# A change to a kernel

A Trainium2 kernel in raw Bass. Each change is traced through the code before it is run; then its result is given, and at the end why.

## The inputs

From the reference program:

~~~python
D_MODEL = 1024
BATCH = 1
SEQ = 256
DEPTH = 1
D_MIX = D_MODEL
RWKV_WIDTH = D_MIX // 2
RWKV_HEAD_DIM = 64
RWKV_HEADS = RWKV_WIDTH // RWKV_HEAD_DIM
DECAY_LORA = 64
ICLR_LORA = 64
GATE_LORA = 128
GLA_V_WIDTH = D_MIX - RWKV_WIDTH
GLA_HEADS = 4
GLA_DV = GLA_V_WIDTH // GLA_HEADS
GLA_DK = GLA_DV // 2
GLA_K_WIDTH = GLA_HEADS * GLA_DK
GLA_GATE_LORA = 16
GLA_TAU = 16.0
GLA_CHUNK = 16
N_GROUPS = 4
EXPERTS_PER_GROUP = 8
N_EXPERTS = N_GROUPS * EXPERTS_PER_GROUP
TOP_K = 2
D_EXPERT = 512
MOE_BLOCK = 128
RMS_EPS = 1e-6
RWKV_GN_EPS = 64e-5
RWKV_SPLITS = (RWKV_WIDTH, RWKV_WIDTH, RWKV_WIDTH, DECAY_LORA, DECAY_LORA, ICLR_LORA, ICLR_LORA, GATE_LORA)
GLA_SPLITS = (GLA_K_WIDTH, GLA_K_WIDTH, GLA_V_WIDTH, GLA_GATE_LORA, GLA_GATE_LORA, GLA_V_WIDTH)
RWKV_COLS = sum(RWKV_SPLITS)
D_IN_PROJ = RWKV_COLS + sum(GLA_SPLITS)
DEPTH_2 = 2
N_EVEN = (DEPTH_2 + 1) // 2
N_ODD = DEPTH_2 // 2
Q_BLOCK = 128
EPS = 1e-6
SB_HEADS = 8
SB_HEAD_DIM = 64
MLA_HEADS = 8
def setup_inputs(seed=0):
    out = dict(first_inputs(seed))
    for name, value in second_inputs(seed + 1).items():
        if name != "x":
            out[name + "_2"] = value
    return out
def setup_inputs(seed=0):
    import zlib
    import numpy as np
    out = dict(_drawn_inputs(seed))
    spreads = {}
    factors = {'rw_ln_b': 4.122,
     'moe_b_coarse': 3.5,
     'moe_b_fine': 3.016,
     'att_q_latent_norm_2': 5.425,
     'att_kv_latent_norm_2': 3.754,
     'att_q_norm_2': 3.385,
     'att_k_norm_2': 4.162,
     'ssm_norm_2': 42.958,
     'ssm_a_re_2': 200.0,
     'dffn_norm_2': 5.68,
     'moe_norm_2': 4.348,
     'ssm_a_im_2': 2.9,
     'ssm_log_dt_2': 2.913,
     'ssm_b_re_2': 2.863,
     'ssm_b_im_2': 3.255,
     'ssm_c_re_2': 2.995,
     'ssm_c_im_2': 2.827}
    for name, (base, spread) in spreads.items():
        noise = np.random.default_rng([zlib.crc32(name.encode()), seed]).standard_normal(out[name].shape)
        drawn = base * np.exp(spread * noise) if base else spread * noise
        out[name] = jnp.asarray(drawn.astype(out[name].dtype))
    for name, factor in factors.items():
        out[name] = (out[name] * factor).astype(out[name].dtype)
    return out
~~~

## The kernel

This version passes the check below. Parts that the changes do not touch are left out, as marked.

~~~python
from contextlib import ExitStack
import numpy as np
import concourse.bass as bass
from concourse import mybir
F32 = mybir.dt.float32
ALU = mybir.AluOpType
ACT = mybir.ActivationFunctionType
AXX = mybir.AxisListType.X
P = 128
T = 256
TT = T // P
D = 1024
KT = D // P
# ... lines 14 to 33 left out
N_E1, F1 = 32, 512
N_E2, F2 = 8, 3584
FC = 512
NFC = F2 // FC
CAP = P
HALF = CAP // 2
QUART = CAP // 4
THIRDS = 3 * QUART
# ... lines 42 to 59 left out
def constants():
# ... lines 61 to 71 left out
    for l in range(1, NLEV + 1):
        b = 2 ** l
        lev.append((ri // b == ci // b) & (ri % b >= b // 2) & (ci % b < b // 2))
# ... lines 75 to 80 left out
    k["before"] = r < c
# ... lines 82 to 98 left out
class Ring:
    def __init__(self, banks, filled, emptied, stages):
        self.banks, self.filled, self.emptied = banks, filled, emptied
        self.at, n = {}, 0
        for name, count in stages:
# ... lines 104 to 112 left out
    def take(self, eng, n):
        eng.wait_ge(self.filled, n + 1)
        return self.bank(n)
    def landed(self, eng, n):
        eng.wait_ge(self.emptied, n + 1)
# ... lines 118 to 127 left out
def block_kernel(nc, a, out):
    ctx = ExitStack()
    with ctx:
        def sb(name, shape, dt=F32, stack=None):
            return (stack or ctx).enter_context(nc.sbuf_tensor(name, shape, dt))
# ... lines 133 to 139 left out
        hT = sb("hT", [P, KT, T])
# ... lines 141 to 149 left out
        def cst(name, i=0, n=None):
            o, m = C0[name]
            n = m if n is None else n
# ... lines 153 to 187 left out
        S = sb("S", [P, NCH, 4, HD], stack=rw)
# ... lines 189 to 208 left out
        flat0, flat2, flath = [x[:].rearrange("p a b -> p (a b)") for x in (slot[0], slot[2], hT)]
# ... lines 210 to 252 left out
        yT = hT[:, 0:4, :]
# ... lines 254 to 256 left out
        hcos = hT[:, 4:8, :].rearrange("p (m c) b -> p m c b", m=2)
# ... lines 258 to 261 left out
        ffn = ExitStack()
        sg = sb("sg", [P, 2, T], stack=ffn)
        hact = sb("hact", [P, 2, 4, T], stack=ffn)
        lg = sb("lg", [P, TT, 36], stack=ffn)
        lm = sb("lm", [P, TT, 32], stack=ffn)
        top = sb("top", [P, TT, 8], stack=ffn)
        wexp = sb("wexp", [P, TT, N_E1], stack=ffn)
        msk = sb("msk", [P, TT, N_E1], stack=ffn)
        rank = sb("rank", [P, TT, N_E1], stack=ffn)
        cnt = sb("cnt", [P, 3], stack=ffn)
        over = sb("over", [P, 1], mybir.dt.int32, stack=ffn)
        sel = sb("sel", [P, 2, TT, CAP], stack=ffn)
        selT = sb("selT", [CAP, T], stack=ffn)
        xgT = sb("xgT", [P, 2, KT, CAP], stack=ffn)
        sgx = sb("sgx", [CAP, FC], stack=ffn)
        hsb = sb("hsb", [CAP, FC], stack=ffn)
        hTs = sb("hTs", [P, 4, CAP], stack=ffn)
        yacc = sb("yacc", [CAP, D], stack=ffn)
        packed8 = ExitStack()
        xgh = sb("xgh", [P, 2, KT, HALF], stack=packed8)
        selh = sb("selh", [P, 2, TT, CAP], stack=packed8)
        selTh = sb("selTh", [CAP, T], stack=packed8)
        yacch = sb("yacch", [CAP, FC], stack=packed8)
        hTh = hTs[:, :, :].rearrange("p a b -> p (a b)")[:, 0:4 * HALF].rearrange("p (a b) -> p a b", a=4)
        rank_o = sb("rank_o", [P, TT, N_E2], stack=packed8)
        wexp_o = sb("wexp_o", [P, TT, N_E2], stack=packed8)
        cnt8 = sb("cnt8", [P, 4, N_E2], stack=packed8)
        hot = sb("hot", [P, 2, N_E2, N_E2], stack=packed8)
        lineup = sb("lineup", [P, N_E2], mybir.dt.int32, stack=packed8)
        packed8.close()
# ... lines 292 to 297 stand in the diff
        part = hact_[0:2 * QUART, 2 * FC:4 * FC].rearrange("p (a b) -> p a b", a=2)
        hq = sg[:, :, :].rearrange("p a b -> p (a b)")[0:QUART, :]
        ffn.close()
        first_in = sem("first_in")
        tables_in = sem("tables_in")
        rows_in = sem("rows_in")
        x_in = sem("x_in")
        lora_in = sem("lora_in")
        up_in = sem("up_in")
        ssm_in = sem("ssm_in")
# ... lines 308 to 359 left out
        down_read = sem("down_read")
# ... lines 361 to 381 left out
        V = Ring(psum[0:4], v_filled, v_emptied, [
# ... lines 383 to 386 left out
            + [("mixT", 2), ("ln2", 2), ("route1", 1), ("ln2b", 2), ("route1b", 1), ("rank1", 1),
               ("att", 4), ("lat", 2), ("q_up", 4), ("kv_up", 4), ("wout2", 3),
               ("dffn", 2), ("wout2b", 1), ("dffnb", 2), ("ffn", 4 * NFC), ("ssm", 4), ("u", 2), ("glu", 3),
# ... lines 390 to 394 left out
        S_ = Ring(psum[4:8], s_filled, s_emptied, [
# ... lines 396 to 400 left out
            + [("ffn", 4 * NFC), ("glu", 4)])
# ... lines 402 to 407 left out
        class Experts:
            def __init__(self, name, count, nfc, used, last_s):
# ... lines 410 to 416 left out
                self.silu, self.sel_ready = sem(name + "_silu"), sem(name + "_sel_ready")
# ... lines 418 to 421 left out
            def items(self, first, last):
                out = []
                for c in range(self.nfc):
                    out += [f"gate{c}"] + [f"hT{c}"] * (not (first and c == 0)) + [f"up{c}"]
# ... lines 426 to 450 left out
        uses = [u + N_E1 // 2 - (i in (3, 4)) for i, u in enumerate(uses)]
        def weight_slot(e, j):
            return 6 + j if e == N_E1 - 1 and j < 2 else 3 * (e % 2) + j
        def weight_load(e, j):
            return 16 * (moe1_use[weight_slot(e, j)] + (1 if weight_slot(e, j) > 5 else e // 2 + 1))
        for n, i in (("a3", 0), ("a0", 1), ("a1", 2), ("a2", 3), ("p0", 4), ("p1", 5)):
# ... lines 457 to 464 left out
        moe1 = Experts("moe1", N_E1, 1, moe1_use, S_.at["rw1_h"] + 1)
        moe2 = Experts("moe2", N_E2, NFC, moe2_use, S_.at["glu"] + 3)
        class Mixed:
            def __init__(self):
                self.filled, self.emptied = sem("mixed_filled"), sem("mixed_emptied")
                self.gate_filled, self.silu = sem("mixed_gate_filled"), sem("mixed_silu")
# ... lines 471 to 477 left out
                for n in range(UNITS):
# ... lines 479 to 481 left out
                    self.seq.append((k, c))
                self.at = {u: n for n, u in enumerate(self.seq)}
                self.chosen = sorted(range(N_E2), key=self.first)
                stages = []
                for k in self.gathers(-1):
                    stages.append((("x", k), self.banks_of(k)))
                for n in range(UNITS + 1):
                    if n:
                        stages.append((("hT", n - 1), 1))
                    if n < UNITS:
                        stages.append((("hid", n), 1))
                    stages += [(("z", k), 4) for k in self.scatters(n)]
                    stages += [(("x", k), self.banks_of(k)) for k in self.gathers(n)]
                    stages += [(("selT", k), 1) for k in self.turns(n)]
                stages += [(("z", k), 4) for k in self.scatters(UNITS + 1)]
                self.ring = Ring(psum[0:4], self.filled, self.emptied, stages)
# ... lines 498 to 516 left out
                return max(i for i in range(n) if self.wide(self.seq[i][0]))
        mix2 = Mixed()
        class Quads:
            def __init__(self):
                self.filled, self.emptied = sem("quads_filled"), sem("quads_emptied")
                self.sel_ready, self.sel_weighted = sem("quads_sel_ready"), sem("quads_sel_weighted")
                self.hid_copied, self.y_copied = sem("quads_hid_copied"), sem("quads_y_copied")
                self.gate_sum, self.silu = sem("quads_gate_sum"), sem("quads_silu")
                self.hid_ready, self.y_half = sem("quads_hid_ready"), sem("quads_y_half")
                self.groups = N_E1 // 4
# ... lines 527 to 540 stand in the diff
        RW_ORDER = (6, 2, 3, 0, 1, 4, 5, 7)
        def rw_item(i):
            return S_.at["rw_k"] + i if i < 3 else S_.at["rw_rest"] + i - 3
        def either(eng, x, inline, dense, packed, gathered=None):
            def rest():
                if gathered is None:
                    dense(x)
                    return
                with eng.If(flag > 1):
                    dense(x)
                with eng.Else():
                    gathered(x)
            eng.wait_ge(route_known, 1 if x is moe1 else 2)
# ... lines 554 to 572 left out
        ROOTS = by_tile_("ln1") + ["gla", "kk"] + by_tile_("gn", "ln2", "halves") + ["lat", "heads"] + \
# ... lines 574 to 577 left out
        def _(sp):
            def load(name, src, ring=None, item=None):
                if isinstance(ring, Ring):
                    sp.wait_ge(ring.filled, item + 1)
                elif ring is not None:
                    sp.wait_ge(ring, item)
                i, n = loads[name]
                sp.dma_start(slot[i][:, 0:src.shape[1], 0:src.shape[2]], src).then_inc(slot_in[i], 16)
# ... lines 586 to 588 left out
            load("g2", a["w_in_gate"])
            load("g0", win(0))
            sp.dma_start(gw2[:], a["gw2"]).then_inc(tables_in, 16)
            load("g1", win(1))
            sp.dma_start(con[:, P:NCONST], a["con"][:, P:NCONST]).then_inc(tables_in, 16)
            sp.dma_start(rows[:], a["rows"].partition_broadcast(P)).then_inc(rows_in, 16)
            load("r3", a["w_in_rest"], S_, S_.at["gl_g"])
            load("g3", win(2), S_, S_.at["gl_qk"] + 1)
            load("r1", win(4), S_, S_.at["gl_v"] + 1)
            load("r0", win(3), S_, S_.at["gl_og"] + 1)
# ... lines 599 to 601 left out
            load("r2", win(5), S_, rw_item(2))
            sp.wait_ge(shifted, 8)
            sp.dma_start(g2, a["rw_g2"][0]).then_inc(gate_in, 16)
            load("o0", a["w_out"][0], S_, S_.at["rw1_tr"] + 5)
            load("o1", a["w_out"][1], v_emptied, V.at["rw1_r"] + 2)
            def flat_slot(i):
                return slot[i][:].rearrange("p a b -> p (a b)")
            def unit(parity, gate, up, down, vwait, swait):
                s = 3 * parity
                if vwait is not None:
# ... lines 612 to 614 left out
                if swait is not None:
                    sp.wait_ge(down_read, swait)
# ... lines 617 to 633 left out
            weight(0, 2, d1)
            weight(N_E1 - 1, 0, g1)
            weight(N_E1 - 1, 1, u1)
            for e in range(2, N_E1):
                if e < N_E1 - 1:
                    sp.wait_ge(gate_read, e - 1)
                    weight(e, 0, g1)
                    sp.wait_ge(gu_read, e - 1)
                    weight(e, 1, u1)
                sp.wait_ge(down_read, e - 1)
# ... lines 644 to 653 stand in the diff
            fg, fu, fd = a["dffn_w_gate_2"], a["dffn_w_up_2"], a["dffn_w_down_2"]
            for u in range(NFC):
                if u == 0:
                    vw, sw = None, None
                    sp.wait_ge(s_filled, S_.at["sqk"] + 4)
                elif u == 1:
                    vw, sw = None, None
                    sp.wait_ge(v_filled, V.at["wout2b"] + 1)
                    sp.dma_start(bT[:], a["bT"]).then_inc(ssm_in, 16)
                    sp.dma_start(cT[:], a["cT"]).then_inc(ssm_in, 16)
                else:
                    vw, sw = N_E1 + u - 1, N_E1 + u - 1
                unit(u % 2, fg[u], fu[u], fd[u], vw, sw)
            load("s0", a["ssm_w_in_2"][0], gu_read, N_E1 + NFC - 1)
            for n, k in (("s1", 0), ("s2", 1)):
                i, _ = loads[n]
                sp.wait_ge(down_read, N_E1 + NFC - 1)
# ... lines 671 to 679 left out
            for n in range(UNITS + 1):
                if n < UNITS:
# ... lines 682 to 685 left out
                    if n >= 2:
                        sp.wait_ge(gate_read, N_E1 + n - 1)
                    sp.dma_start(flat_slot(s), g2_[chunk(n), :, :].rearrange("o p n -> (o p) n")
                                 ).then_inc(slot_in[s], 16)
                    if n >= 2:
                        sp.wait_ge(gu_read, N_E1 + NFC + n - 1)
                    sp.dma_start(flat_slot(s + 1), u2_[chunk(n), :, :].rearrange("o p n -> (o p) n")
                                 ).then_inc(slot_in[s + 1], 16)
                if n:
                    s = 3 * ((n - 1) % 2) + 2
                    if n >= 3:
                        sp.wait_ge(down_read, N_E1 + NFC + n - 2)
# ... lines 698 to 706 left out
        def _(pe):
            def mm(o, l, r, start=True, stop=True):
                return nc.tensor.matmul(o, l, r, start=start, stop=stop)
# ... lines 710 to 725 left out
            def project_T(o, w, c, width=P):
                for k in range(KT):
                    last = mm(o, w[:, k, c:c + width], hT[:, k, :], k == 0, k == KT - 1)
                return last
            def project(o, w, t, c, n):
                for k in range(KT):
                    last = mm(o, hT[:, k, t * P:t * P + P], w[:, k, c:c + n], k == 0, k == KT - 1)
# ... lines 733 to 977 left out
            def mixed_half(t, c, ks):
                w = arrived(pe, f"o{c}")
                for k in ks:
                    last = mm(wout.bank(2 * t + c)[:, :], hT[:, k, t * P:t * P + P], w[:, k, :], k == 4, k == 3)
# ... lines 982 to 1051 left out
            def expert_hidden(parity, loaded, hid, vn, blocks, at=None):
                vf, ve, vp = hid
                i = 3 * parity if at is None else at
# ... lines 1055 to 1062 left out
            def expert_down(parity, loaded, hid, out_, vn, sn, norm=None):
                vf, ve, vp = hid
# ... lines 1065 to 1078 left out
            def expert(parity, loaded, hid, out_, vn, sn, at=None):
                expert_hidden(parity, loaded, hid, vn, range(4), at)
                expert_down(parity, loaded, hid, out_, vn, sn)
            def dense(x):
                hid, out_ = (x.hid_filled, x.hid_emptied, 0), (x.out_filled, x.out_emptied, 0)
                pairs = x.count * x.nfc // 2
                whole = pairs - 1 if x is moe1 else pairs
                with pe.Fori(0, whole) as i:
                    for s in range(2):
                        k = [x.used[3 * s + j] + i + 1 for j in range(3)]
                        expert(s, k, hid, out_, 8 * i + 4 * s + 4, 8 * i + 4 * s + 4)
                if x is moe1:
                    n = 8 * whole + 4
                    expert(0, [x.used[j] + pairs for j in range(3)], hid, out_, n, n)
                    expert(1, [1, 1, x.used[5] + pairs], hid, out_, n + 4, n + 4, 6)
            def gathered(x):
                def hidden(bank, b, half, parity, arrived_, at=None):
                    j = (3 * parity if at is None else at) + half
                    pe.wait_ge(slot_in[j], 16 * arrived_)
                    for q in range(KT):
                        last = mm(psum[bank % 4][:, :], xgT[:, b, q, :], slot[j][:, q, :], q == 0, q == KT - 1)
                    last.then_inc(x.x_filled, 1)
                def gather(n, b, bank):
                    for j in range(2):
                        if n is not None:
# ... lines 1104 to 1111 left out
                def turn_hidden(n, bank, up_item):
                    pe.wait_ge(x.x_emptied, up_item + 1)
                    o = psum[bank % 4]
                    for f in range(4):
                        last = nc.tensor.transpose(o[:, f * CAP:f * CAP + CAP], hsb[:, f * P:f * P + P], ident)
                    last.then_inc(x.x_filled, 1)
                def down_proj(n, c, parity, arrived_, before):
                    j = 3 * parity + 2
                    w = slot[j][:].rearrange("p a b -> p (a b)").rearrange("p (t n) -> p t n", t=4)
                    pe.wait_ge(slot_in[j], 16 * arrived_)
                    pe.wait_ge(x.x_emptied, n + 1)
                    if c == 0 and before is not None:
                        pe.wait_ge(x.y_emptied, 2 * before + 2)
                    for h in range(2):
                        for f in range(4):
                            last = mm(psum[4 + h][:, :], hTs[:, f, :], w[:, f, h * 512:h * 512 + 512],
                                      c == 0 and f == 0, c == x.nfc - 1 and f == 3)
                        if c == x.nfc - 1:
                            last.then_inc(x.y_filled, 1)
                    if c < x.nfc - 1:
                        last.then_inc(down_read, 1)
# ... lines 1133 to 1142 left out
                def one(i, k, base, first, last):
# ... lines 1144 to 1147 left out
                    for c in range(x.nfc):
# ... lines 1149 to 1154 left out
                        ahead_ = x is moe1 and last
                        if ahead_:
                            hidden(ph + at[f"gate{c}"], b, 0, par, 1, 6)
                        else:
                            hidden(ph + at[f"gate{c}"], b, 0, par, loaded(i, k, c, 0))
                        if f"hT{c}" in at:
                            n = base + at[f"hT{c}"]
                            pe.wait_ge(x.x_emptied, n - 3)
                            turn_hidden(n, ph + at[f"hT{c}"],
# ... lines 1164 to 1167 left out
                        if ahead_:
                            hidden(ph + at[f"up{c}"], b, 1, par, 1, 6)
                        else:
                            hidden(ph + at[f"up{c}"], b, 1, par, loaded(i, k, c, 1))
                        if f"hT{c}" in at:
                            ki, cc = (k, c - 1) if c else (k - 1, x.nfc - 1)
                            down_proj(base + at[f"hT{c}"], cc, 1 - par,
# ... lines 1175 to 1191 left out
                turn_hidden(n, x.phase(1, False) + len(x.items(False, True)), up_item)
                i = x.count // 2 - 1
                down_proj(n, x.nfc - 1, (x.nfc + x.nfc - 1) % 2, loaded(i, 1, x.nfc - 1, 2), x.count - 1)
                scatter(x.count - 1)
            def packed(x):
# ... lines 1197 to 1201 left out
                def hidden(n, part):
# ... lines 1203 to 1206 left out
                    if m.wide(k) and part == 0 and m.gates_before(n):
                        before = m.wide_before(n)
                        pe.wait_ge(m.silu, before + 1)
                        if ROOM[m.seq[before][0]] == THIRDS:
                            ring.landed(pe, ring.at["hid", before])
                    if ROOM[k] == CAP:
                        w = weights(n, part)
                        o = ring.claim(pe, ring.at["hid", n]) if part else psum[7]
# ... lines 1215 to 1218 left out
                    if ROOM[k] == THIRDS and part == 0:
                        gate, up = weights(n, 0), weights(n, 1)
                        for q in range(KT):
                            for i in range(4):
                                c_ = slice(QUART * min(i, 2), QUART * min(i, 2) + QUART)
                                last = mm(psum[7][QUART * i:QUART * i + QUART, :], xgT[:, b, q, c_],
# ... lines 1225 to 1227 left out
                    if ROOM[k] == THIRDS:
                        o, up = ring.claim(pe, ring.at["hid", n]), slot[3 * (n % 2) + 1]
# ... lines 1230 to 1235 left out
                    if part == 0:
                        o = ring.claim(pe, ring.at["hid", n])
                        weights(n, 0)
                        weights(n, 1)
                    else:
                        o = ring.bank(ring.at["hid", n])
# ... lines 1242 to 1248 left out
                def turn_hidden(n):
                    ring.landed(pe, ring.at["hid", n])
                    o = ring.claim(pe, ring.at["hT", n])
                    w = ROOM[m.seq[n][0]]
                    for f in range(4):
                        last = nc.tensor.transpose(o[:, f * w:f * w + w], hsb[0:w, f * P:f * P + P], ident[0:w, 0:w])
                    last.then_inc(ring.filled, 1)
                def down_proj(n):
                    k, c = m.seq[n]
                    w = weights(n, 2)[:].rearrange("p a b -> p (a b)").rearrange("p (t n) -> p t n", t=4)
                    ring.landed(pe, ring.at["hT", n])
                    lane = m.lane(k)
                    if m.wide(k) and c == 0 and lane:
                        pe.wait_ge(m.y_emptied, 2 * lane)
                    if ROOM[k] == CAP:
                        for h in range(2):
                            for f in range(4):
                                last = mm(psum[4 + h][:, :], hTs[:, f, :], w[:, f, h * 512:h * 512 + 512],
                                          c == 0 and f == 0, c == NFC - 1 and f == 3)
                            if c == NFC - 1:
                                last.then_inc(m.y_filled, 1)
                    elif ROOM[k] == THIRDS:
                        for f in range(4):
                            for i in range(4):
                                c_ = slice(QUART * min(i, 2), QUART * min(i, 2) + QUART)
                                last = mm(psum[4][QUART * i:QUART * i + QUART, :], hTs[:, f, c_],
                                          w[:, f, (i // 3) * 512:(i // 3) * 512 + 512],
                                          c == 0 and f == 0, c == NFC - 1 and f == 3)
                        if c == NFC - 1:
                            last.then_inc(m.y_filled, 1)
                        for f in range(2):
                            for i in range(2):
                                last = mm(psum[5][HALF * i:HALF * i + HALF, :], hTs[:, f + 2 * i, 0:HALF],
                                          w[:, f + 2 * i, 512:1024], c == 0 and f == 0, c == NFC - 1 and f == 1)
                        if c == NFC - 1:
                            last.then_inc(m.y_filled, 1)
                    else:
                        if c == 0 and lane:
                            pe.wait_ge(m.yh_emptied, lane)
                        for f in range(4):
                            for h in range(2):
                                last = mm(psum[6][64 * h:64 * h + 64, :], hTh[:, f, :],
                                          w[:, f, h * 512:h * 512 + 512],
                                          c == 0 and f == 0, c == NFC - 1 and f == 3)
                        if c == NFC - 1:
                            last.then_inc(m.yh_filled, 1)
                    if c < NFC - 1:
                        last.then_inc(down_read, 1)
# ... lines 1297 to 1318 left out
                for n in range(UNITS + 1):
                    if n < UNITS:
                        hidden(n, 0)
                    if n:
                        turn_hidden(n - 1)
                    if n < UNITS:
                        hidden(n, 1)
                    if n:
                        down_proj(n - 1)
# ... lines 1328 to 1335 left out
            def quads(x):
# ... lines 1337 to 1339 left out
                    return slot[weight_slot(e, j)]
                def hidden(e):
                    g, c = e // 4, slice(QUART * (e % 4), QUART * (e % 4) + QUART)
                    if e % 4 == 0:
                        ring.landed(pe, ring.at["x", g] + 1)
                    w = [weights(e, 0), weights(e, 1)]
                    o = ring.claim(pe, ring.at["hid", e])
                    for q in range(KT // 2):
                        for i in range(4):
                            k = q + KT // 2 * (i // 2)
# ... lines 1350 to 1357 stand in the diff
                                                   ident[0:QUART, 0:QUART])
                    last.then_inc(ring.filled, 1)
                def down_proj(e):
                    w = weights(e, 2)[:].rearrange("p a b -> p (a b)").rearrange("p (t n) -> p t n", t=4)
                    ring.landed(pe, ring.at["hT", e])
                    o = ring.claim(pe, ring.at["y", e])
# ... lines 1364 to 1370 stand in the diff
                    ring.landed(pe, ring.at["y", 4 * g + 3])
                    for j in range(4):
                        t, c = j // 2, j % 2
                        mm(ring.claim(pe, ring.at["z", g] + j)[:, :], selTq[:, t * P:t * P + P],
                           yq[:, c * 512:c * 512 + 512]).then_inc(ring.filled, 1)
                def turn_choice(g):
                    pe.wait_ge(m.sel_weighted, g + 1)
                    o = ring.claim(pe, ring.at["selT", g])
# ... lines 1379 to 1385 stand in the diff
                        scatter(g - 1)
                    if j == 1:
# ... lines 1388 to 1395 stand in the diff
                pe.wait_ge(m.sel_ready, g + 1)
                for j in range(2):
                    o = ring.claim(pe, ring.at["x", g] + j)
                    for q in range(4):
                        c = (4 * j + q) * P
                        for t in range(TT):
                            last = mm(o[:, q * P:q * P + P], xn[:, t, c:c + P], sel[:, g % 2, t, :], t == 0, t == 1)
                    last.then_inc(ring.filled, 1)
            def gather_mixed(k):
                m, ring = mix2, mix2.ring
# ... lines 1406 to 1417 left out
            def experts(x, rank_item, *sparse):
                pe.wait_ge(ranked, 1 if x is moe1 else 2)
                b = V.claim(pe, rank_item)
                n = x.count
                mm(b[:, 0:n], cst("before"), msk[:, 0, 0:n])
                mm(b[:, n:2 * n], cst("before"), msk[:, 1, 0:n], True, False)
# ... lines 1424 to 1428 left out
                if x is moe1:
# ... lines 1430 to 1542 left out
            out_proj(("p0", "p1"), "wout2", "dffn")
# ... lines 1544 to 1547 left out
            hid, out_ = (V.filled, V.emptied, V.at["ffn"]), (S_.filled, S_.emptied, S_.at["ffn"])
            for u in range(NFC + 1):
                if u < NFC:
                    expert_hidden(u % 2, arrivals(u), hid, V.at["ffn"] + 4 * u, (0,))
                if u:
                    expert_down((u - 1) % 2, arrivals(u - 1), hid, out_, V.at["ffn"] + 4 * u - 4, S_.at["ffn"] + 4 * u - 4,
                                "ssm" if u == NFC else None)
                if u < NFC:
                    expert_hidden(u % 2, arrivals(u), hid, V.at["ffn"] + 4 * u, (1, 2, 3))
# ... lines 1557 to 1626 left out
        def _(act):
# ... lines 1628 to 1715 left out
            for d in range(DIRS):
# ... lines 1717 to 1728 left out
                if d:
                    for t in range(TT):
                        empty(S_.at["rw1_gate"] + t, (gate_[:, t, :], whole, 1.0))
                    for j in range(2):
                        empty(S_.at["rw1_mixg"] + j, (hT[:, 4 + 2 * j:6 + 2 * j, :].rearrange("p a b -> p (a b)"),
# ... lines 1734 to 1747 left out
            for t in range(TT):
                b = V.take(act, V.at["mixT"] + t)
                f(hT[:, 0:4, t * P:t * P + P], b[:, :].rearrange("p (k c) -> p k c", k=4), ACT.Copy
# ... lines 1751 to 1760 left out
            def gathered(x):
                def one(i, k, base, first, last):
                    at = {n: j for j, n in enumerate(x.items(first, last))}
                    ph = x.phase(k, first)
                    for c in range(x.nfc):
                        act.wait_ge(x.x_filled, base + at[f"gate{c}"] + 1)
                        if not (first and c == 0):
                            up = at[f"up{c - 1}"] if c else x.back[f"up{x.nfc - 1}"]
                            act.wait_ge(x.x_emptied, base + up + 1)
                        f(sgx[:, :], psum[(ph + at[f"gate{c}"]) % 4][:, :], ACT.Silu).then_inc(x.silu, 1)
                x.walk(act, one)
            for t in range(TT):
                root(f"ln2{t}", st[:, 6 + t:7 + t], st[:, 4 + t:5 + t])
            for t in range(TT):
                act.wait_ge(logit_max, t + 1)
                f(lg[:, t, 0:4], lg[:, t, 0:4], ACT.Exp, bias=st[:, 10 + t:11 + t], accum_out=st[:, 12 + t:13 + t])
                f(wexp[:, t, :], lm[:, t, :], ACT.Exp, bias=st[:, 14 + t:15 + t])
# ... lines 1778 to 1792 stand in the diff
                        ring.landed(act, ring.at["y", e - 1])
                    f(part[:, 1, :], b[2 * QUART:CAP, :], ACT.Copy).then_inc(m.y_copied, 1)
            either(act, moe1, False, dense, quads, gathered)
            act.wait_ge(half_done, 1)
            for t in range(TT):
                f(xgT[:, t, :, :].rearrange("p a b -> p (a b)"), x_sb[:, t, :], ACT.Square,
                  accum_out=st[:, t:t + 1]).then_inc(half_squares, 1)
            for t in range(TT):
                root(f"halves{t}", st[:, 32 + 2 * t:34 + 2 * t], st[:, 36 + 2 * t:38 + 2 * t])
# ... lines 1802 to 1836 left out
            for hp in range(HP):
# ... lines 1838 to 1845 left out
                empty(pair_item("stick", hp), (hT[:, hp, :], lambda b: b[:, 0:T], 1.0))
                empty(pair_item("latent", hp), (hT[:, 4 + hp, :], lambda b: b[:, 0:T], 1.0))
# ... lines 1848 to 1851 left out
            for u in range(NFC):
                gates(V.at["ffn"], V.at["ffn"] + 4 * u, 0, V.filled, V.emptied, silu_done)
# ... lines 1854 to 1874 left out
            def packed(x):
                m, ring = mix2, mix2.ring
                for n, (k, c) in enumerate(m.seq):
# ... lines 1878 to 1881 left out
                    else:
                        src = ring.take(act, ring.at["hid", n])
                    act.sem_inc(gate_read, 1)
                    if n:
                        ring.landed(act, ring.at["hid", n - 1])
                    f(sgx[rows_, :], src[rows_, :], ACT.Silu).then_inc(m.silu, 1)
                    if ROOM[k] == THIRDS:
                        b = ring.take(act, ring.at["hid", n])
# ... lines 1890 to 1977 left out
        def _(dve):
            own = Own(dve, dve_own)
            vec = nc.vector
            def tt(o, x, y, op):
                return vec.tensor_tensor(o, x, y, op)
            def ts(o, x, s1, op0, s2=None, op1=None):
                return vec.tensor_scalar(o, x, s1, s2, op0, op1) if op1 is not None else \
# ... lines 1985 to 1993 left out
            def flat(x):
                return x.rearrange("p a b -> p (a b)")
# ... lines 1996 to 2021 left out
            def turned(name, t, j):
                b = V.take(dve, tile_item(name, t, j))
                tt(hT[:, 4 * j:4 * j + 4, t * P:t * P + P], b[:, :].rearrange("p (k c) -> p k c", k=4),
# ... lines 2025 to 2087 left out
            for d in range(DIRS):
                dve.wait_ge(gl_val, d + 2)
                own(tt(flat(gR[:, d]), gP[:, d, 0, :], flat(qkT[:, 0:2, :]), ALU.mult))
                own(tt(flat(gK[:, d]), gP[:, d, 1, :], flat(qkT[:, 2:4, :]), ALU.mult))
                own.settle()
                tt(flat(gKh[:, d]), gP[:, d, 2, :], flat(qkT[:, 2:4, :]), ALU.mult).then_inc(gl_ops, 1)
# ... lines 2094 to 2187 left out
            own(tt(flat(BK[:, 1]), sca[:, 2, :], sca[:, 0, :], ALU.subtract))
            own(tt(flat(BKh[:, 1]).rearrange("p (k s) -> p k s", s=CH), spread(by_chunk[:, :, CH - 1], CH),
# ... lines 2190 to 2195 left out
            do(tt(flat(kk[:, :, :]), flat(kk[:, :, :]), kkn, ALU.mult))
            dve.wait_ge(rw_kd, 1)
            do(tt(sca[:, 1, :], sca[:, 1, :], flat(kk[:, :, :]), ALU.mult))
# ... lines 2199 to 2201 left out
            own(tt(flat(BKh[:, 0]), flat(BKh[:, 0]), sca[:, 1, :], ALU.mult))
            own(tt(flat(BK[:, 0]), flat(BK[:, 0]), sca[:, 1, :], ALU.mult))
# ... lines 2204 to 2353 left out
            def unit_hidden(hid, n, silus, parity, blocks):
                vf, ve, vp, done = hid
# ... lines 2356 to 2360 left out
            def unit_out(out_, sn, credit, weight, added=None):
                sf, se, sp_ = out_
                dve.wait_ge(se, sn + credit)
                for t in range(TT):
                    for c in range(2):
# ... lines 2366 to 2369 left out
                        if added is not None:
                            dve.wait_ge(se, sn + 2 * t + c + 1)
                            added(t, c)
                dve.sem_inc(down_read, 1)
            def unit(hid, out_, n, sn, credit, silus, parity, weight):
                unit_hidden(hid, n, silus, parity, range(4))
# ... lines 2376 to 2378 left out
            def dense(x):
                dve.sem_inc(x.hid_emptied, 4)
                dve.sem_inc(x.out_emptied, 4)
                if x is moe2:
# ... lines 2383 to 2394 left out
            def gathered(x):
                gain = "moe" if x is moe2 else "ln2"
# ... lines 2397 to 2400 left out
                def take(n):
                    dve.wait_ge(x.x_filled, n + 1)
# ... lines 2403 to 2410 left out
                def outputs(e):
# ... lines 2412 to 2414 left out
                    dve.sem_inc(down_read, 1)
# ... lines 2416 to 2423 left out
                def one(i, k, base, first, last):
# ... lines 2425 to 2430 left out
                    for c in range(x.nfc):
                        dve.wait_ge(x.silu, x.nfc * e + c + 1)
                        dve.sem_inc(gate_read, 1)
                        dve.sem_inc(x.x_emptied, 1)
                        if f"hT{c}" in at:
                            take(base + at[f"hT{c}"])
                            vec.tensor_copy(hTs[:, :, :].rearrange("p a b -> p (a b)"),
                                            psum[(ph + at[f"hT{c}"]) % 4][:, :]).then_inc(x.x_emptied, 1)
                        take(base + at[f"up{c}"])
                        tt(hsb[:, :], psum[(ph + at[f"up{c}"]) % 4][:, :], sgx[:, :], ALU.mult).then_inc(x.x_emptied, 1)
# ... lines 2441 to 2462 left out
            def packed(x):
# ... lines 2464 to 2472 left out
                def turned_hidden(n):
                    b = ring.take(dve, ring.at["hT", n])
# ... lines 2475 to 2478 left out
                    else:
                        vec.tensor_copy(flat(hTh), b[:, 0:4 * HALF]).then_inc(ring.emptied, 1)
                def gated(n):
                    b = ring.take(dve, ring.at["hid", n])
                    dve.wait_ge(m.silu, n + 1)
                    w = ROOM[m.seq[n][0]]
                    if w == CAP:
                        tt(hsb[:, :], b[:, :], sgx[:, :], ALU.mult).then_inc(ring.emptied, 1)
                    elif w == THIRDS:
                        c = sum(ROOM[k] == THIRDS for k, _ in m.seq[:n + 1])
                        tt(hsb[HALF:w, :], psum[7][w:CAP, :], sgx[HALF:w, :], ALU.mult)
                        dve.wait_ge(m.up_copied, c)
                        signal(tt(part[:, 1, :], b[0:HALF, :], part[:, 0, :], ALU.add), m.up_sum, c)
                        tt(hsb[0:HALF, :], part[:, 1, :], sgx[0:HALF, :], ALU.mult).then_inc(ring.emptied, 1)
                    else:
                        tt(hsb[0:HALF, :], b[HALF:CAP, :], sgx[0:HALF, :], ALU.mult).then_inc(ring.emptied, 1)
                    dve.sem_inc(gu_read, 1)
                def outputs(n):
# ... lines 2497 to 2513 left out
                    dve.sem_inc(down_read, 1)
# ... lines 2515 to 2546 left out
            def quads(x):
                m, ring = quads1, quads1.ring
                def weigh(g):
                    for t in range(TT):
                        o = by_expert(sel[:, g % 2, t, :])
                        ins = tt(o, o, spread(wexp[:, t, 4 * g:4 * g + 4], QUART), ALU.mult)
                    ins.then_inc(m.sel_weighted, 1)
                def places(g):
                    for j in range(2):
                        b = ring.take(dve, ring.at["x", g] + j)
                        tt(xgT[:, g % 2, 4 * j:4 * j + 4, :], b[:, :].rearrange("p (q c) -> p q c", q=4),
                           spread(pcol("ln2", 4 * j, 4), P), ALU.mult).then_inc(ring.emptied, 1)
                def halves(o, b, i, j):
                    rows_ = slice(QUART * j, QUART * j + QUART)
                    return tt(o, b[rows_, :], part[rows_, i, :], ALU.add)
                def add(g):
                    for j in range(4):
                        t, c = j // 2, j % 2
# ... lines 2565 to 2584 stand in the diff
                        b = ring.take(dve, ring.at["selT", g])
# ... lines 2586 to 2593 stand in the diff
                    halves(yq[rows_, 0:512], b, 1, 0).then_inc(m.y_half, 1)
                    halves(yq[rows_, 512:1024], b, 1, 1).then_inc(ring.emptied, 1)
                add(m.groups - 1)
                dve.wait_ge(m.y_half, N_E1)
                ring.landed(dve, ring.total - 1)
            def in_order(b):
                n = N_E2
                iota = cst("iota")[:, 0:n]
                key, pos, spare = cnt8[:, 1, :], cnt8[:, 2, :], cnt8[:, 3, :]
                do(vec.tensor_copy(cnt8[:, 0, :], b[:, 2 * n:3 * n]))
# ... lines 2604 to 2620 left out
            def by_order():
                n = N_E2
                for src, dst in ((rank, rank_o), (wexp, wexp_o)):
# ... lines 2624 to 2626 left out
                    if dst is rank_o:
# ... lines 2628 to 2631 left out
            def choose_quad(g):
                m = quads1
                for t in range(TT):
                    ins = tt(by_expert(sel[:, g % 2, t, :]), tiled(cst("iota")[:, 0:QUART], 4),
                             spread(rank[:, t, 4 * g:4 * g + 4], QUART), ALU.is_equal)
                ins.then_inc(m.sel_ready, 1)
# ... lines 2638 to 2645 left out
            def ranks(k, x, item):
# ... lines 2647 to 2649 left out
                if x is moe2:
# ... lines 2651 to 2656 left out
                if x is moe2:
# ... lines 2658 to 2661 left out
                choose_quad(0)
                do(ts(cnt[:, 1:2], cnt[:, 0:1], QUART + 0.5, ALU.is_ge))
# ... lines 2664 to 2674 left out
            def half_means(t):
# ... lines 2676 to 2680 left out
                signal(ts(b, st[:, 2 + t:3 + t], st[:, 4 + t:5 + t], ALU.mult, EPS, ALU.add), meansq,
                       ROOTS.index(f"halves{t}") + 1)
            def half_scale(t):
                r = slice(32 + 2 * t, 34 + 2 * t)
                rooted_(f"halves{t}")
# ... lines 2686 to 2768 left out
            strictly = cst("before").unsqueeze(1).unsqueeze(1).to_broadcast([P, 2, 2, P])
# ... lines 2770 to 2907 left out
            hid, out_ = (V.filled, V.emptied, V.at["ffn"], silu_done), (S_.filled, S_.emptied, S_.at["ffn"])
            for u in range(NFC + 1):
                if u < NFC:
                    unit_hidden(hid, V.at["ffn"] + 4 * u, 4 * u, u % 2, (0,))
                if u:
                    unit_out(out_, S_.at["ffn"] + 4 * u - 4, 0, lambda t: 1.0, dense_added if u == NFC else None)
                if u < NFC:
                    unit_hidden(hid, V.at["ffn"] + 4 * u, 4 * u, u % 2, (1, 2, 3))
# ... lines 2916 to 2918 left out
            dve.wait_ge(S_.emptied, S_.at["ffn"] + 4 * NFC)
# ... lines 2920 to 3009 left out
def layout(x):
# ... lines 3011 to 3029 left out
    w_in, att = x["w_in"], x["att_w_in_2"]
    return {
# ... lines 3032 to 3035 left out
        "att_w_in_2": across(att[:, :, 0:1536]),
        "att_w_latent": across(att[:, :, 1536:], 416)[0],
        "att_w_out_2": across(x["att_w_out_2"]),
# ... lines 3039 to 3073 left out
~~~

## The check

Each version is built for the chip and then run in the instruction-level simulator with its race detector on. The run must end, and the outputs must be finite and agree with the reference within bounds. A version can fail by a data race, a semaphore race, a deadlock, NaN or inf, wrong values, a read of memory that it has not written, or a refusal by the build. The simulator fills memory that was never written with NaN and refuses most reads of bytes that still belong to an earlier tile.

## Change 1, to the kernel above

~~~diff
--- before.py
+++ after.py
@@ -292,6 +292,7 @@
         yq = sb("yq", [P, D], stack=ffn)
         selTq = sb("selTq", [P, T], stack=ffn)
         hTq = sb("hTq", [P, 4, QUART], stack=ffn)
+        hTl = sb("hTl", [P, 4, QUART], stack=ffn)
         slot += [sb(f"slot{i}", [P, KT, FC], stack=ffn) for i in (6, 7)]
         hact_ = hact[:, :, :, :].rearrange("p a b c -> p (a b c)")
         gq, uq = hact_[0:QUART, 0:FC], hact_[0:QUART, FC:2 * FC]
@@ -527,14 +528,21 @@
                 stages = [(("x", 0), 2)]
                 for e in range(N_E1):
                     g, j = e // 4, e % 4
-                    stages.append((("hid", e), 1))
+                    if e < N_E1 - 1:
+                        stages.append((("hid", e), 1))
                     if j == 0 and g:
                         stages.append((("z", g - 1), 4))
                     if j == 1:
                         stages.append((("selT", g), 1))
                     if j == 2 and g + 1 < self.groups:
                         stages.append((("x", g + 1), 2))
-                    stages += [(("hT", e), 1), (("y", e), 1)]
+                    if e == N_E1 - 3:
+                        stages.append((("hid", N_E1 - 1), 1))
+                    if e == N_E1 - 2:
+                        stages.append((("hT", N_E1 - 1), 1))
+                    if e < N_E1 - 1:
+                        stages.append((("hT", e), 1))
+                    stages.append((("y", e), 1))
                 stages.append((("z", self.groups - 1), 4))
                 self.ring = Ring(psum, self.filled, self.emptied, stages)
         quads1 = Quads()
@@ -644,10 +652,10 @@
                 weight(e, 2, d1)
             load("a3", a["att_w_latent"], gu_read, N_E1)
             load("a0", a["att_w_in_2"][0])
-            load("a1", a["att_w_in_2"][1], down_read, N_E1)
+            load("a1", a["att_w_in_2"][1], down_read, N_E1 - 1)
             load("a2", a["att_w_in_2"][2])
             load("p0", a["att_w_out_2"][0])
-            load("p1", a["att_w_out_2"][1])
+            load("p1", a["att_w_out_2"][1], down_read, N_E1)
             sp.wait_ge(mixed, 3)
             sp.dma_start(wq_up[:], a["att_w_q_up_2"][0].rearrange("(t p) n -> p t n", p=P)).then_inc(up_in, 16)
             sp.dma_start(wkv_up[:], a["att_w_kv_up_2"][0]).then_inc(up_in, 16)
@@ -1350,8 +1358,8 @@
                             last = mm(o[QUART * i:QUART * i + QUART, :], xgT[:, g % 2, k, c], w[i % 2][:, k, :],
                                       q == 0, q == KT // 2 - 1)
                     last.then_inc(ring.filled, 1)
-                def turn_hidden(e):
-                    pe.wait_ge(m.hid_ready, e + 1)
+                def turn_hidden(e, n):
+                    pe.wait_ge(m.hid_ready, n)
                     o = ring.claim(pe, ring.at["hT", e])
                     for f in range(4):
                         last = nc.tensor.transpose(o[:, f * QUART:f * QUART + QUART], hq[:, f * P:f * P + P],
@@ -1364,7 +1372,7 @@
                     for q in range(2):
                         for i in range(4):
                             f = q + 2 * (i // 2)
-                            last = mm(o[QUART * i:QUART * i + QUART, :], hTq[:, f, :],
+                            last = mm(o[QUART * i:QUART * i + QUART, :], (hTq if e < N_E1 - 1 else hTl)[:, f, :],
                                       w[:, f, (i % 2) * 512:(i % 2) * 512 + 512], q == 0, q == 1)
                     last.then_inc(ring.filled, 1)
                 def scatter(g):
@@ -1379,7 +1387,7 @@
                     for t in range(TT):
                         last = nc.tensor.transpose(o[:, t * P:t * P + P], sel[:, g % 2, t, :], ident)
                     last.then_inc(ring.filled, 1)
-                for e in range(N_E1):
+                for e in range(N_E1 - 2):
                     g, j = e // 4, e % 4
                     hidden(e)
                     if j == 0 and g:
@@ -1388,8 +1396,15 @@
                         turn_choice(g)
                     if j == 2 and g + 1 < m.groups:
                         gather_quad(g + 1)
-                    turn_hidden(e)
+                    if e == N_E1 - 3:
+                        hidden(N_E1 - 1)
+                    turn_hidden(e, e + 1)
                     down_proj(e)
+                hidden(N_E1 - 2)
+                turn_hidden(N_E1 - 1, N_E1 - 1)
+                turn_hidden(N_E1 - 2, N_E1)
+                down_proj(N_E1 - 2)
+                down_proj(N_E1 - 1)
                 scatter(m.groups - 1)
             def gather_quad(g):
                 m, ring = quads1, quads1.ring
@@ -1778,15 +1793,22 @@
                 f(st[:, 18 + t:19 + t], top[:, t, 1:2], ACT.Exp, bias=st[:, 14 + t:15 + t]).then_inc(logit_exp, 1)
             def quads(x):
                 m, ring = quads1, quads1.ring
-                for e in range(N_E1):
+                def hid(e, n, before):
                     b = ring.take(act, ring.at["hid", e])
                     act.sem_inc(gate_read, 1)
                     act.sem_inc(gu_read, 1)
-                    if e:
-                        ring.landed(act, ring.at["hid", e - 1])
+                    if before is not None:
+                        ring.landed(act, ring.at["hid", before])
                     f(part[:, 0, :], b[2 * QUART:CAP, :], ACT.Copy).then_inc(m.hid_copied, 1)
-                    act.wait_ge(m.gate_sum, e + 1)
+                    act.wait_ge(m.gate_sum, n)
                     f(sgx[0:QUART, :], gq[:, :], ACT.Silu).then_inc(m.silu, 1)
+                for e in range(N_E1):
+                    if e < N_E1 - 2:
+                        hid(e, e + 1, e - 1 if e else None)
+                    if e == N_E1 - 3:
+                        hid(N_E1 - 1, N_E1 - 1, N_E1 - 3)
+                    if e == N_E1 - 2:
+                        hid(e, N_E1, N_E1 - 1)
                     b = ring.take(act, ring.at["y", e])
                     act.sem_inc(down_read, 1)
                     if e:
@@ -2565,20 +2587,30 @@
                         b = ring.take(dve, ring.at["z", g] + j)
                         o = x_sb[:, t, c * 512:c * 512 + 512]
                         tt(o, b[:, :], o, ALU.add).then_inc(ring.emptied, 1)
+                def both_halves(e, n):
+                    b = ring.take(dve, ring.at["hid", e])
+                    dve.wait_ge(m.hid_copied, n)
+                    if n > 1:
+                        dve.wait_ge(m.hid_ready, n - 1)
+                    halves(gq[:, :], b, 0, 0).then_inc(m.gate_sum, 1)
+                    halves(uq[:, :], b, 0, 1).then_inc(ring.emptied, 1)
+                def product(e, n):
+                    dve.wait_ge(m.silu, n)
+                    ring.landed(dve, ring.at["hid", e])
+                    tt(hq[:, :], uq[:, :], sgx[0:QUART, :], ALU.mult).then_inc(m.hid_ready, 1)
+                def hidden_turned(e):
+                    b = ring.take(dve, ring.at["hT", e])
+                    vec.tensor_copy(flat((hTq if e < N_E1 - 1 else hTl)[:, :, :]), b[:, 0:P]).then_inc(ring.emptied, 1)
                 places(0)
                 for e in range(N_E1):
                     g, j = e // 4, e % 4
                     if j == 0:
                         weigh(g)
-                    b = ring.take(dve, ring.at["hid", e])
-                    dve.wait_ge(m.hid_copied, e + 1)
-                    halves(gq[:, :], b, 0, 0).then_inc(m.gate_sum, 1)
-                    halves(uq[:, :], b, 0, 1).then_inc(ring.emptied, 1)
-                    if j == 1 and g + 1 < m.groups:
-                        choose_quad(g + 1)
-                    dve.wait_ge(m.silu, e + 1)
-                    ring.landed(dve, ring.at["hid", e])
-                    tt(hq[:, :], uq[:, :], sgx[0:QUART, :], ALU.mult).then_inc(m.hid_ready, 1)
+                    if e < N_E1 - 2:
+                        both_halves(e, e + 1)
+                        if j == 1 and g + 1 < m.groups:
+                            choose_quad(g + 1)
+                        product(e, e + 1)
                     if j == 0 and g:
                         add(g - 1)
                     if j == 1:
@@ -2586,8 +2618,16 @@
                         vec.tensor_copy(selTq[:, :], b[:, 0:T]).then_inc(ring.emptied, 1)
                     if j == 2 and g + 1 < m.groups:
                         places(g + 1)
-                    b = ring.take(dve, ring.at["hT", e])
-                    vec.tensor_copy(flat(hTq[:, :, :]), b[:, 0:P]).then_inc(ring.emptied, 1)
+                    if e == N_E1 - 3:
+                        both_halves(N_E1 - 1, N_E1 - 1)
+                    if e == N_E1 - 2:
+                        both_halves(e, N_E1)
+                        hidden_turned(N_E1 - 1)
+                        product(e, N_E1)
+                    if e < N_E1 - 1:
+                        hidden_turned(e)
+                    if e == N_E1 - 3:
+                        product(N_E1 - 1, N_E1 - 1)
                     b = ring.take(dve, ring.at["y", e])
                     dve.wait_ge(m.y_copied, e + 1)
                     rows_ = slice(QUART * j, QUART * j + QUART)
~~~

### Trace

1. Hunks in order:
- SBUF: adds `hTl` `[P, 4, QUART]`, 512 B per partition, between `hTq` and slots 6 and 7.
- Ring stages: `("hid",31)` moves after `selT` of expert 29; `("hT",31)` moves before `("hT",30)`.
- SP: `a1` waits `down_read >= 31`, not 32; `p1` gains `down_read >= 32`.
- PE: `turn_hidden(e, n)` waits `hid_ready >= n`; `down_proj` picks `hTl` for e=31; the loop stops at 29 with an explicit tail.
- ACT: `hid(e, n, before)` runs for 31 inside trip 29 and for 30 in trip 30.
- DVE: `both_halves`, `product` and `hidden_turned` are split out and reordered at the tail, with a new `hid_ready` wait.

2. Do the stages match PE issue order? Call `hid28` item a. The stages give: z6 a+1..a+4, hT28 a+5, y28 a+6, hid29 a+7, selT7 a+8, hid31 a+9, hT29 a+10, y29 a+11, hid30 a+12, hT31 a+13, hT30 a+14, y30 a+15, y31 a+16, z7 a+17..a+20. PE in trip 29 issues `hidden(29)`, `turn_choice(7)`, `hidden(31)`, `turn_hidden(29, 30)`, `down_proj(29)`. The tail issues `hidden(30)`, `turn_hidden(31, 31)`, `turn_hidden(30, 32)`, `down_proj(30)`, `down_proj(31)`, `scatter(7)`. The order is identical and the total is unchanged. Trips 30 and 31 had j=2 and j=3 with g=7, so no gather or selT is lost.

3. `emptied` is a count, so DVE increments must follow the same order. Trip 29: `both_halves(29,30)` a+7; `product(29,30)`; selT a+8; `both_halves(31,31)` a+9; `hidden_turned(29)` a+10; `product(31,31)`; y29 a+11. Trip 30: `both_halves(30,32)` a+12; `hidden_turned(31)` a+13; `product(30,32)`; `hidden_turned(30)` a+14; y30 a+15. Trip 31: y31 a+16. Then `add(7)`. It matches item for item, so every `take` and `landed` has its own meaning.

4. Ordinary trips. Trip 0: n=1, no `hid_ready` wait, `hid_copied >= 1`, `gate_sum` becomes 1, `silu >= 1`, `hid_ready` becomes 1. Trip 13 (j=1, g=3): n=14, the wait is `hid_ready >= 13`, set by `product(12)`; `choose_quad(4)` still sits between the halves and the product. For e=25, `choose_quad(7)` is reached, because 25 < 30, and `places(7)` at e=26 is outside the guard. Nothing is skipped.

5. Does the copy into `part[:, 0, :]` overrun a reader? ACT `hid(31, 31, 29)` waits `hid29` landed, whose last reader is `halves(uq...)`. `hid(30, 32, 31)` waits `hid31` landed. The `hid_copied` counts are 30, 31, 32, which equal the n values DVE waits for. Closed by `ring.landed(act, ring.at["hid", before])`.

6. gq and uq are now rewritten before `hT29` is taken, a shorter chain than before. `both_halves(31,31)` follows `wait_ge(hid_ready, 30)`, so `product(29)` has finished reading uq. That product waited `silu >= 30`, so ACT has finished reading gq. For `both_halves(30,32)`, `hid_ready >= 31` covers `product(31)`, which waited `silu >= 31`. The wait also matters for same-engine hazards. The true RAW, uq into the product, is held by `ring.landed(dve, ring.at["hid", e])`.

7. sgx: the 31st Silu waits `gate_sum >= 31`, incremented by an instruction that waited `hid_ready >= 30`; the product reading the old sgx is done. The 32nd repeats this with 31. Closed.

8. hq is also a single buffer crossed by the swap. Can `product(31)` overwrite hq before PE has transposed expert 29? DVE runs `hidden_turned(29)` first, whose `take` of a+10 requires the last transpose of 29 to complete; the matmul queue completes in program order by the TensorE page. Can `product(30)` overwrite 31's? `hidden_turned(31)` takes a+13 first. In the other direction, `turn_hidden(31)` waits 31 and `turn_hidden(30)` waits 32; increments run 29→30, 31→31, 30→32, and the 31st cannot occur before hT29 is filled. Each wait has one meaning.

9. hTq and hTl. `hidden_turned(30)` overwrites hTq after DVE took y29 (a+11), which completes `down_proj(29)`. `down_proj(30)` waits hT30 landed. hTl is written once, by `hidden_turned(31)`; `down_proj(31)` waits `ring.landed(pe, ring.at["hT", e])` at a+13. `b[:, 0:P]` is 128 columns against 4*32, so the whole of hTl is written. As stationary operand `[P, 32]` in fp32 it has the same form as hTq.

10. Does the tail block? PE claim of a+9 needs a+1 emptied, done by `add(6)` in trip 28. ACT in trip 29 finishes hid29, then needs hid31 filled: PE needs only selT7, whose `sel_weighted >= 8` came in trip 28. ACT's `gate_sum >= 31` needs DVE past product 29 and selT7, both available. DVE then needs hT29, and PE has `hid_ready` at 30. y29: PE needs hT29 landed; ACT needs y28 landed; DVE needs `y_copied >= 30`. hid30: PE issues it after y29; ACT takes it after y29 and needs hid31 landed. DVE needs hT31, and PE has 31. Silu 32 needs only `both_halves(30)`. Then hT30, y30, y31. z7 claims need a+9..a+12, already emptied. No cycle.

11. Weight slots. Experts 28 and 30 use slots 0..2, 29 uses 3..5, 31 uses 6, 7 and 5. The slot 6 and 7 loads are issued before the e>=2 loads, so `hidden(31)` can run early. `weight(30, 0)` waits `gate_read >= 29`, reached when hid28 is taken; counts through hid29 keep their order. `weight(31, 2)` into slot 5 waits `down_read >= 30`, which is y29 taken. The swap touches no counted load.

12. The attention loads: a3→0, a0→1, a1→2, a2→3, p0→4, p1→5. `gu_read >= 32` now comes from hid30, the last hidden PE issues, so slots 0, 1, 3 and 4 are free. Slot 2 is last read by `down_proj(30)`; `down_read >= 31` is y30 taken. Slot 5 is last read by `down_proj(31)`, guarded by the new 32. Do the other branches keep this? In `dense` and `gathered`, DVE increments `down_read` once per expert after its outputs; 31 means e=30 is done, and e=30 is parity 0, slot 2. Their expert 31 uses 6 and 7 (`at` = 6), with slot 5 for down. Safe in all three.

13. PSUM: each item owns a bank until emptied. Inside a hid bank ACT reads first and DVE waits `hid_copied`; a y bank has `y_copied`. No new sharing of a bank. hid31 writes its four 32-row quadrants as any other expert does.

14. Space and overlay: `hTl` moves slots 6 and 7 up by 512 B. The full SBUF total cannot be formed because many allocations are left out. The waits that free the earlier phase's bytes before the slot 6 loads are also left out; the printed lines show no conflict. packed8's overlay of these bytes belongs to the later MoE.

15. Weighing: no printed line gives a fault. The riskiest access is `product(31)` writing hq while expert 29 might still be transposed, closed by the `take` of hT29 in `hidden_turned(29)`. The early release of slot 2 closes on the y30 count. A residual risk lies in the 512 B shift under unseen allocations. The forecast is a pass.

Verdict before the run: it passes the check (chance of passing: 87 in 100).

### Result

The version passed the check. It also gave the right result on a Trainium2 chip.

## Why change 1 passed

A near version failed with a data race:

~~~text
RaceCondition: Single-core race (core 0)
WRITE(hact) without proper synchronization with prior op READ(hact) which is DVE instruction #587, but this WRITE is only synchronized with DVE instructions through #586.
Prior Instruction I-13084 : DVE TensorTensor wait:S[quads_emptied]>=139 out=[dt.float32@sg_set:[[512, 32], [1, 512]]] in=[dt.float32@hact_set+512:[[2048, 32], [1, 512]], dt.float32@sgx_set:[[512, 32], [1, 512]]] op=AluOpType.mult  update:S[quads_hid_ready]++1
[cut]
~~~

From that version to this one:

~~~diff
--- before.py
+++ after.py
@@ -2591,4 +2591,6 @@
                     b = ring.take(dve, ring.at["hid", e])
                     dve.wait_ge(m.hid_copied, n)
+                    if n > 1:
+                        dve.wait_ge(m.hid_ready, n - 1)
                     halves(gq[:, :], b, 0, 0).then_inc(m.gate_sum, 1)
                     halves(uq[:, :], b, 0, 1).then_inc(ring.emptied, 1)
~~~

The easiest break is the tail of `both_halves`. Trip 29 runs `product(29)`, copies selT, then runs `both_halves(N_E1 - 1, N_E1 - 1)`, which rewrites `uq` before hT29 is taken. In the kernel before the change, DVE took hT of the same expert before the next halves. That transpose had waited `hid_ready`, so the take proved the product complete. The selT take proves nothing about `product(29)`.

The new `dve.wait_ge(m.hid_ready, n - 1)` with n=31 requires 30 increments, the 30th being `product(29)`'s. With n=32 it requires `product(31)`'s.

The near version lacks only that wait. Its message names the prior read: an `ALU.mult` of `hact_set+512` (`uq`) and `sgx`, waiting `quads_emptied>=139`. The ring has 152 items, so hid28 is item 131 and hid29 is item 138; landed means 139, hence `product(29)`. The message does not print the writer; likely it is `halves(uq[:, :], b, 0, 1)` of expert 31. That expert 30's halves lacked order behind `product(31)` too follows from the code; not run.

The deciding rule comes from the message: a DVE write over bytes that an earlier DVE instruction reads must be ordered by synchronization, and queue order does not count. The VectorE page warns of same-engine read-after-write; it measures no write-after-read case. The version's right result on a chip is given; the near version on a chip is not run.

The trace in hindsight. The forecast was right. Step 6 decided it: it saw the chain was "shorter" and closed `uq` with `wait_ge(hid_ready, 30)` and `hid_ready >= 31`, which are the counts the near version lacked. Step 15 ranks `hq` as riskiest, while the near run broke at `uq`. Recounted, hid29 is item 138 and its landed wait 139. Step 14 rested on left-out allocations and left-out waits before the slot 6 and 7 loads; the pass settles that the 512 B shift builds and runs in the simulator, and the chip run gave the right result.

To carry over. When a software-pipelined tail moves an engine's next write of a scratch buffer ahead of the cross-engine take that used to follow the last read, check that a wait that proves that read complete, with the right count, or, for a read by the same engine, an explicit drain, stands before the write.
